# A change to a kernel

A Trainium2 kernel in raw Bass. Each change is traced through the code before it is run; then its result is given, and at the end why.

## The inputs

From the reference program:

~~~python
D_MODEL = 1024
BATCH = 1
SEQ = 128
DEPTH = 2
DEC_BATCH = 1
DEC_SEQ = 128
PAST_LEN = 128
GRID_W = 64
BR_WIDTH = 512
N_BRANCH = 3
RET_HEADS = 4
RET_DK = BR_WIDTH // RET_HEADS
RET_DV = BR_WIDTH // RET_HEADS
RET_CHUNK = 128
NA_HEADS = 4
NA_HD = BR_WIDTH // NA_HEADS
NA_ROWS = 8
NA_COLS = 16
NA_QBLOCK = 16
NA_KBLOCK = 32
CTX_QBLOCK = 128
HG_HEADS = 4
HG_DK = BR_WIDTH // HG_HEADS
HG_DV = BR_WIDTH // HG_HEADS
HG_CHUNK = 32
ROPE_BASE = 10000.0
D_FF = 2816
N_EXPERTS = 8
TOP_K = 2
N_DENSE = (DEPTH + 1) // 2
N_MOE = DEPTH // 2
N_MOD = 6
EPS = 1e-6
F_MIN = 1e-30
NEG_INF = -1e30
D_IN = 12 * BR_WIDTH + N_BRANCH * D_MODEL
SPLITS = [BR_WIDTH * i for i in range(1, 13)]
F32 = jnp.float32
kernel_name = 'hybrid_prefix_diffusion_trunk_step'
_drawn_inputs = setup_inputs
def setup_inputs(seed: int = 0) -> dict:
    key = jax.random.key(seed)
    ks = jax.random.split(key, 24)
    D, W = D_MODEL, BR_WIDTH
    def n(k, shape, s):
        return s * jax.random.normal(k, shape, F32)
    hh = jnp.arange(RET_HEADS, dtype=F32)
    gamma_logit = jnp.log1p(-(2.0 ** (-5.0 - hh))) + (5.0 + hh) * jnp.log(2.0)
    return {
        'x_prompt': n(ks[0], (BATCH, SEQ, D), 1.0),
        'x_sample': n(ks[1], (DEC_BATCH, DEC_SEQ, D), 1.0),
        'c': n(ks[2], (DEC_BATCH, D), 1.0),
        'cache_na_k': n(ks[3], (DEC_BATCH, DEPTH, PAST_LEN, NA_HEADS, NA_HD), 1.0),
        'cache_na_v': n(ks[4], (DEC_BATCH, DEPTH, PAST_LEN, NA_HEADS, NA_HD), 1.0),
        'state_ret': n(ks[5], (DEC_BATCH, DEPTH, 2, RET_HEADS, RET_DK, RET_DV), 1.0),
        'state_hgrn': n(ks[6], (DEC_BATCH, DEPTH, 2, HG_HEADS, HG_DK, HG_DV), 0.5),
        'c_ctx': n(ks[7], (D,), 1.0),
        'w_mod': n(ks[8], (DEPTH, D, N_MOD * D), 0.5 * D ** -0.5),
        'b_mod': n(ks[9], (DEPTH, N_MOD * D), 0.02),
        'norm_g': 1.0 + n(ks[10], (DEPTH, 4, D), 0.02),
        'w_in': n(ks[11], (DEPTH, D, D_IN), D ** -0.5),
        'ret_decay': gamma_logit + n(ks[12], (DEPTH, 2, RET_HEADS), 0.1),
        'na_rpb': n(ks[13], (DEPTH, NA_HEADS, 2 * NA_ROWS - 1, 2 * NA_COLS - 1), 0.1),
        'hg_lb': n(ks[14], (DEPTH, 2, HG_HEADS * HG_DK), 0.1),
        'hg_norm': 1.0 + n(ks[15], (DEPTH, HG_HEADS * HG_DV), 0.02),
        'w_br': n(ks[16], (DEPTH, N_BRANCH, W, D), W ** -0.5),
        'w_o': n(ks[17], (DEPTH, D, D), D ** -0.5),
        'w_ffn_gu': n(ks[18], (N_DENSE, D, 2 * D_FF), D ** -0.5),
        'w_ffn_down': n(ks[19], (N_DENSE, D_FF, D), D_FF ** -0.5),
        'w_router': n(ks[20], (N_MOE, D, N_EXPERTS), D ** -0.5),
        'w_exp_gu': n(ks[21], (N_MOE, N_EXPERTS, D, 2 * D_FF), D ** -0.5),
        'w_exp_down': n(ks[22], (N_MOE, N_EXPERTS, D_FF, D), D_FF ** -0.5),
    }
def setup_inputs(seed=0):
    import zlib
    import numpy as np
    out = dict(_drawn_inputs(seed))
    spreads = {}
    factors = {}
    for name, (base, spread) in spreads.items():
        noise = np.random.default_rng([zlib.crc32(name.encode()), seed]).standard_normal(out[name].shape)
        drawn = base * np.exp(spread * noise) if base else spread * noise
        out[name] = jnp.asarray(drawn.astype(out[name].dtype))
    for name, factor in factors.items():
        out[name] = (out[name] * factor).astype(out[name].dtype)
    return out
~~~

## The kernel

This version passes the check below. Parts that the changes do not touch are left out, as marked.

~~~python
from contextlib import ExitStack
import numpy as np
import concourse.bass as bass
from concourse import mybir
F32 = mybir.dt.float32
R32 = mybir.dt.float32r
I32 = mybir.dt.int32
U32 = mybir.dt.uint32
ALU = mybir.AluOpType
ACT = mybir.ActivationFunctionType
AX_X = mybir.AxisListType.X
P = 128
D = 1024
KD = D // P
W = 512
H = 4
HD = W // H
L = 2
E = 8
# ... lines 20 to 24 left out
GRID_W, NA_COLS = 64, 16
EPS, F_MIN = 1e-6, 1e-30
SLOTS = 3
SLAB = KD * 2 * FS + 2 * D
UNIT = 2048
NPART = SLAB // UNIT
NLEV = 7
CONST_W = {"ident": P, "cos": HD, "sin": HD, "above": P, "below": P, "mask_above": P, "mask_below": P,
           "ramp_up": P, "ramp_down": P, "window": P, "iota": 2 * P, "half": 2, "age": 2, "before": P, "ones": P}
# ... lines 34 to 38 left out
NCONST = _at
BR_AFTER = {13: 0, 15: 1, 17: 2}
STAGED = [0, 1, 4, 5, 7, 8, 9]
NSLAB_MOD = 12
MOD_FIRST = 4
# ... lines 44 to 50 stand in the diff
        slabs = [("mod", n // NSLAB_MOD, n % NSLAB_MOD) for n in range(L * NSLAB_MOD)]
    for j in range(NWIN):
        slabs.append(("win", l, j))
        if j in BR_AFTER:
            slabs.append(("br", l, BR_AFTER[j]))
    return slabs + [("wo", l, 0), ("skip", l, 0), ("wo", l, 1)] + [("skip", l, 1)] * (l == L - 1)
MIX_SLABS = [[key for key in layer_slabs(l) if key[0] in ("win", "br", "wo")] for l in range(L)]
MIX_UNITS = 2 * len(MIX_SLABS[0])
STEP = {key[0:1] + key[2:]: c for c, key in enumerate(MIX_SLABS[0])}
def ring_plan():
    uses, before, at, plan = [0] * SLOTS, [None] * SLOTS, 0, {}
    for l in range(L):
# ... lines 63 to 65 left out
        for key in todo:
            s = at % SLOTS
            at += 1
            if key[0] != "skip":
                plan[key] = (s, uses[s], before[s])
                uses[s] += key[0] != "ffn"
                before[s] = key
    assert at % SLOTS == 0
    return plan, before
def program(nc, x, c_t, b_mod_t, norm_t, lb_t, decay, hgn, rpb, cache_kt, cache_v, s_ret, s_hg, router, consts, levels,
            w_mod, w_in, w_br, w_o, w_ff, y, new_k, new_v, new_ret, new_hg):
    plan, before0 = ring_plan()
    per_expert = [len(range(s, NFS, SLOTS)) for s in range(SLOTS)]
    with ExitStack() as ctx:
        def sb(name, width, dt=F32):
            return ctx.enter_context(nc.sbuf_tensor(name, [P, width], dt))[:, :]
        def sem(name):
            return ctx.enter_context(nc.semaphore(name))
        def shared(whole, parts):
            with ExitStack() as first:
                a = [first.enter_context(nc.sbuf_tensor(n, [P, w], F32))[:, :] for n, w in whole]
            return a, [sb(n, w, R32) for n, w in parts]
        rings = [shared([(f"ring{s}", SLAB)], [(f"ring_lo{s}", SLAB)]) for s in range(SLOTS)]
        ring, ring_lo = [r[0][0] for r in rings], [r[1][0] for r in rings]
        x_sb = sb("x_sb", 2 * D).rearrange("p (g c) -> p g c", g=2)
        gkt = "p (g k t) -> p g k t"
        h_hi, h_lo = (sb(n, 2 * D, R32).rearrange(gkt, g=2, k=KD) for n in ("h_hi", "h_lo"))
        wide = sb("wide", 2 * D)
        xn = wide.rearrange("p (g c) -> p g c", g=2)
        stage = wide.rearrange("p (b g c) -> p b g c", b=2, g=2)
        merged = xn
        h32 = wide.rearrange(gkt, g=2, k=KD)
        (rv_hi, rg_hg), (w_hi0,) = shared([("rv_hi", 2 * W), ("rg_hg", 2 * W)], [("w_hi0", UNIT)])
        w_hi1 = sb("w_hi1", UNIT, R32)
        bt_hi, bt_lo = (v.rearrange("p (g k t) -> p g k t", g=2, k=4) for v in (w_hi1[:, 0:D], w_hi1[:, D:2 * D]))
        (nv, state_out), (w_hi2,) = shared([("nv", 2 * W), ("state_out", 2 * W)], [("w_hi2", UNIT)])
        w_hi = [w_hi0, w_hi1, w_hi2]
        m_hi = [r[:, 2 * UNIT:3 * UNIT] for r in ring_lo]
        rv_hi = rv_hi.rearrange("p (g c) -> p g c", g=2)
        rg_hg = rg_hg.rearrange("p (g c) -> p g c", g=2)
        nv = nv.rearrange("p (g c) -> p g c", g=2)
        gate = sb("gate", 2 * D)
        gates = gate.rearrange("p (g c) -> p g c", g=2)
# ... lines 109 to 115 stand in the diff
        kdec = u1[:, 2 * D:3 * D].rearrange("p (d c) -> p d c", d=2)
        ratt = u1[:, 3 * D:4 * D].rearrange(ght, g=2, h=H)
        qdec = u1[:, 4 * D:5 * D].rearrange("p (d h t) -> p d h t", d=2, h=H)
        rope = u1[:, 5 * D:6 * D].rearrange("p (b c) -> p b c", b=2)
        nqT, nkT = (u2[:, i * D:(i + 1) * D].rearrange(ght, g=2, h=H) for i in (0, 1))
        lg1 = u2[:, 2 * D:3 * D].rearrange("p (h s t) -> p h s t", h=H, s=2)
        lg0 = u2[:, 3 * D:3 * D + W].rearrange("p (h t) -> p h t", h=H)
        pT0 = u2[:, 3 * D + W:4 * D].rearrange("p (h t) -> p h t", h=H)
        pT1 = u2[:, 4 * D:5 * D].rearrange("p (s h t) -> p s h t", s=2, h=H)
        hq, f_pre, f_suf, k_f, k_b, f_sufx = (u1[:, i * D:(i + 1) * D] for i in range(6))
        b_prex, q_lev, k_lev = (u2[:, i * D:(i + 1) * D] for i in range(3))
        hatt = u2[:, 4 * D:5 * D]
        act_s = u[:, 0:2 * W].rearrange("p (t c) -> p t c", t=2)[:, :, 0:FS]
        act_v = u[:, D:2 * D].rearrange("p (b t c) -> p b t c", b=2, t=2)
        act_hi, act_lo = (v.rearrange("p (t j m) -> p t j m", t=2, j=2) for v in (act_hi, act_lo))
        e_out = u[:, 3 * D:11 * D]
        br_ = sb("br", 2 * D)
# ... lines 133 to 138 left out
        state0 = sb("state0", 2 * W).rearrange("p (d h c) -> p d h c", d=2, h=H)
        cache = sb("cache", 2 * W)
        ckT = cache[:, 0:W].rearrange("p (h t) -> p h t", h=H)
        cv = cache[:, W:2 * W]
        over_out = cache
        level_mask = sb("level_mask", 8 * P, I32).rearrange("p (v t) -> p v t", v=8)
        con = sb("con", NCONST)
        hgn_sb = sb("hgn_sb", W)
        rout_w = sb("rout_w", KD * E).rearrange("p (k e) -> p k e", k=KD)
        cond = sb("cond", KD * 2).rearrange("p (k g) -> p k g", k=KD)
# ... lines 149 to 155 stand in the diff
        lbw = sb("lbw", 6 * 8).rearrange("p (n c) -> p n c", n=6)
        lb = sb("lb", L * 8).rearrange("p (l n) -> p l n", l=L)
        olb = sb("olb", L * 8).rearrange("p (l n) -> p l n", l=L)
        dec = sb("dec", L * 8)
        lgw = sb("lgw", 2 * L * 8).rearrange("p (n c) -> p n c", n=2)
        lg = sb("lg", L * 8).rearrange("p (l d h) -> p l d h", l=L, d=2)
        kd = sb("kd", L * 8).rearrange("p (l d h) -> p l d h", l=L, d=2)
# ... lines 163 to 181 left out
        count = sb("count", E, I32)
        r1 = sb("r1", 2 * E).rearrange("p (g e) -> p g e", g=2)
        ps = ctx.enter_context(nc.psum_tensor("ps", [P, 8, 512], F32))
# ... lines 185 to 190 left out
        slab_in = [sem(f"slab_in{s}") for s in range(SLOTS)]
        part_in = [[sem(f"part{p}_in{s}") for s in range(SLOTS)] for p in range(NPART)]
# ... lines 193 to 202 left out
        cond_ready = sem("cond_ready")
# ... lines 204 to 209 left out
        declog_ready = sem("declog_ready")
        lg_ready = sem("lg_ready")
        kdx_ready = sem("kdx_ready")
        kdexp_ready = sem("kdexp_ready")
# ... lines 214 to 219 stand in the diff
        mod_rest = sem("mod_rest_ready")
        mod_ready = sem("mod_ready")
        sq_ready = sem("sq_ready")
        ms_ready = sem("ms_ready")
# ... lines 224 to 265 left out
        mix_hi = sem("mix_hi_ready")
        mix_lo = sem("mix_lo_ready")
        mix_half = sem("mix_half_used")
# ... lines 269 to 328 left out
        def released(key):
            kind, l, i = key
            return {"mod": (mod_done, NSLAB_MOD * l + i + 1), "win": (win_done, NWIN * l + i + 1),
                    "br": (pr_done, 6 * l + 2 * i + 2), "wo": (wo_done, 2 * l + i + 1),
                    "ffn": (down_done, i + 1)}[kind]
# ... lines 334 to 340 stand in the diff
        part_used = (gua_done, gu_done, down_done)
        def part_loaded(p, e, i):
            return part_in[p][i % SLOTS], e * (16 * per_expert[i % SLOTS]) + 16 * (i // SLOTS + 1)
        @block.sync
        def _(sp):
            source = {"win": w_in, "br": w_br, "wo": w_o, "ffn": w_ff}
            def load(key):
                s, _, before = plan[key]
                if before is not None and before[0] != "ffn":
                    sp.wait_ge(*released(before))
                if key[0] == "ffn":
                    if before[0] == "ffn":
                        load_parts(0, key[2], before[2] + 1)
                    else:
                        load_parts(0, key[2], None, 0, NPART - 1)
                        if key[2] == SLOTS - 1:
# ... lines 357 to 360 left out
                src = w_mod[key[1] * NSLAB_MOD + key[2]] if key[0] == "mod" else source[key[0]][key[1], key[2]]
                sp.dma_start(ring[s][:, 0:src.shape[1]], src).then_inc(slab_in[s], 16)
            def last_parts(l, n):
                sp.wait_ge(wo_done, 2 * l + 2)
                for i in range(SLOTS):
                    load_parts(n, i, None, NPART - 1, NPART)
            def load_parts(n, i, used, first=0, end=NPART):
                for p in range(first, end):
                    if used is not None:
                        sp.wait_ge(part_used[p], used)
                    part = slice(p * UNIT, (p + 1) * UNIT)
                    sp.dma_start(ring[i % SLOTS][:, part], w_ff[n, i][:, part]).then_inc(part_in[p][i % SLOTS], 16)
            for l in range(L):
                slabs = layer_slabs(l)
                if l == 0:
                    for s in range(SLOTS):
                        load(slabs[s])
                    with sp.Fori(1, MOD_TURNS) as t:
                        for s in range(SLOTS):
                            sp.wait_ge(mod_done, t * SLOTS + (s - SLOTS + 1))
                            sp.dma_start(ring[s][:, 0:KD * 512], w_mod[t * SLOTS + s]).then_inc(slab_in[s], 16)
                    slabs = slabs[MOD_TURNS * SLOTS:]
                for key in slabs:
                    if key[0] != "skip":
                        load(key)
# ... lines 386 to 388 left out
            for s in range(SLOTS):
# ... lines 390 to 392 left out
            def rest_of(e):
                for i in range(SLOTS, NFS):
                    load_parts(e + 1, i, e * NFS + (NFS + i - SLOTS + 1))
            with sp.Fori(0, E - 1) as e:
                rest_of(e)
                for s in range(SLOTS):
                    load_parts(e + 2, s, e * NFS + (NFS + max(i for i in range(NFS) if i % SLOTS == s) + 1))
            rest_of(E - 1)
            for q in (s_kout, s_vout, s_srout, s_shout):
                sp.wait_ge(q, 16 * L)
            sp.wait_ge(s_yout, 16)
        @block.gpsimd
        def _(pool):
            pool.dma_start(cond, c_t).then_inc(s_cond, 16)
# ... lines 407 to 410 left out
            def power(out, in_, done, n):
                pool.tensor_tensor(out, in_, con_("half")[:, 0:1].broadcast_to([P, n]), ALU.pow).then_inc(done, 1)
            for l in range(L):
# ... lines 414 to 453 left out
            pool.wait_ge(x_new, 2 * L)
            pool.dma_start(y, x_sb).then_inc(s_yout, 16)
        @block.scalar
        def _(act):
            A = nc.scalar.activation
            chain = [0]
            def pair(v):
                return v.rearrange("p (b c) -> p b c", b=2)
            def link(ins):
                chain[0] += 1
                ins.then_inc(act_step, 1)
# ... lines 465 to 471 stand in the diff
            act.wait_ge(decabs_ready, 1)
            link(A(lgw[:, 0, :], lgw[:, 0, :], ACT.Exp, scale=-1.0))
            A(lgw[:, 0, :], lgw[:, 0, :], ACT.Ln, bias=con_("ones")[:, 0:1]).then_inc(declog_ready, 1)
            act.wait_ge(kdx_ready, 1)
            A(kd, kd, ACT.Exp).then_inc(kdexp_ready, 1)
            def squares_x(l, n):
                if n == 0 and l == 0:
                    act.wait_ge(s_x, 16)
                else:
                    act.wait_ge(x_new, 2 * l + (n == 2))
# ... lines 482 to 491 stand in the diff
                    act.wait_ge(xt_done, w + g + 1)
                    for k in range(4, KD):
                        m = 0 if n == 0 else 3
                        ins = A(h32[:, g, k, :], ps[:, 5 + 2 * g, (k - 4) * P:(k - 3) * P], ACT.Identity,
                                scale=modc[:, m + 1, k, g:g + 1], bias=modc[:, m, k, g:g + 1])
                    ins.then_inc(ht_act, 1)
            def post_norm(l, n, src):
                for g in range(2):
                    ins = A(xn[:, g, :], src[g], ACT.Square, accum_out=ss[:, g:g + 1])
                ins.then_inc(sq_ready, 1)
                act.wait_ge(rs_ready, 4 * l + n + 1)
                for g in range(2):
                    ins = A(xn[:, g, :], src[g], ACT.Copy, scale=rs[:, g:g + 1])
                ins.then_inc(post_read, 1)
            def softmax(l, lgt, off, done, ready):
                act.wait_ge(done, l + 1)
                for h in range(H):
                    v = lgt[:, h] if off else lgt[:, h, :]
                    v = v.rearrange("p s t -> p (s t)") if off else v
                    ins = A(v, v, ACT.Exp, bias=negmax[:, off + h:off + h + 1],
                            accum_out=psums[:, off + h:off + h + 1])
                ins.then_inc(ready, 1)
            def panel(l, j):
                act.wait_ge(win_done, NWIN * l + j + 1)
                func = ACT.Copy
                if j in STAGED:
# ... lines 518 to 525 left out
                    if j == 7:
                        func = ACT.Silu
                elif j in (2, 10):
                    dst = [rv_hi[:, g, :] for g in range(2)]
                elif j in (3, 11):
# ... lines 531 to 533 left out
                    func = ACT.Silu
# ... lines 535 to 546 left out
                for g in range(2):
                    ins = A(dst[g], ps[:, 2 * (j % 2) + g, :], func)
                ins.then_inc(win_read, 1)
            def input_hi(l, n):
                for g in range(2):
                    act.wait_ge(ht_dve, 4 * l + n + g + 1)
                    act.wait_ge(ht_act, 4 * l + n + g + 1)
                    A(h_hi[:, g], h32[:, g], ACT.Copy).then_inc(h_hi_ready, 1)
            def mix_split(l, m):
                if m >= MIX_UNITS:
                    return
                key, half, b, count = mix_unit(l, m)
                s, u, _ = plan[key]
                act.wait_ge(slab_in[s], 16 * (u + 1))
                if m >= SLOTS:
# ... lines 562 to 567 stand in the diff
                A(bt_hi.rearrange("p g k t -> p g (k t)"), ps[:, bank:bank + 2, :], ACT.Copy).then_inc(brt_hi, 1)
            def split(p, e, i, count):
                act.wait_ge(*part_loaded(p, e, i))
                if count is not None:
                    act.wait_ge(part_used[p], count)
                A(w_hi[p], ring[i % SLOTS][:, p * UNIT:(p + 1) * UNIT], ACT.Copy).then_inc(hi_ready[p], 1)
            def gather_hi(e):
                act.wait_ge(gather_done, e + 1)
                for b in range(2):
                    A(h_hi[:, 0, 4 * b:4 * b + 4, :].rearrange("p k m -> p (k m)"), ps[:, 2 + b, :], ACT.Copy)\
                        .then_inc(gather_read_act, 1)
            def ffn(tiles, e, last, first=False):
                base = e * NFS
                for i in range(NFS):
# ... lines 582 to 585 left out
                    if not (i == 0 and first):
                        act.wait_ge(act_ready, base + i)
                    A(act_s[:, 0:tiles, :], ps[:, 4:4 + tiles, 0:FS], ACT.Silu).then_inc(sil_ready, 1)
# ... lines 589 to 593 left out
                    A(act_hi[:, 0:tiles].rearrange("p t j m -> p t (j m)"), ps[:, 6:6 + tiles, 0:FS], ACT.Copy)\
                        .then_inc(acth_ready, 1)
                    split(2, e, i, None if i == 0 and first else base + i)
# ... lines 597 to 602 left out
            def expert(e, last):
                base = e * NFS + NFS
                rows_out = e_out[:, bass.ds(e * D, D)].rearrange("p (b c) -> p b c", b=2)
                def read_sums():
                    act.wait_ge(down_done, base + NFS)
                    A(rows_out, ps[:, 0:2, :], ACT.Copy).then_inc(acc_read, 1)
                n = act.value_load(count[0:1, bass.ds(e, 1)])
                with act.If(n > P):
                    act.wait_ge(over_gather_done, e + 1)
                    A(h_hi[:, 1].rearrange("p (b k) m -> p b (k m)", b=2), ps[:, 4:6, :], ACT.Copy)
                    A(weighT[:, 0], ps[:, 6, 0:2 * P].rearrange("p (g m) -> p g m", g=2), ACT.Copy).then_inc(over_read_act, 1)
                    ffn(2, e + 1, last)
                    read_sums()
                    A(pair(over_out), ps[:, 2:4, :], ACT.Copy).then_inc(over_acc_read, 1)
                    if not last:
                        gather_hi(e + 1)
                with act.Else():
                    act.sem_inc(over_read_act, 1)
                    act.sem_inc(over_acc_read, 1)
                    ffn(1, e + 1, last)
# ... lines 623 to 628 stand in the diff
                for d in range(2):
                    for h in range(H):
                        A(ratt[:, d, h, :], con_(("above", "below")[d]), ACT.Exp, scale=lg[:, l, d, h:h + 1])
                        ins = A(q_dec[:, d, h, :], con_(("ramp_up", "ramp_down")[d]), ACT.Exp,
                                scale=lg[:, l, d, h:h + 1])
                ins.then_inc(exps_ready, 1)
# ... lines 635 to 645 stand in the diff
                    mix_split(l, m)
                for j in range(NWIN):
                    c = STEP["win", j]
                    mix_split(l, 2 * c + 3)
# ... lines 650 to 658 left out
                    if j == 6:
# ... lines 660 to 662 left out
                        A(state_out.rearrange("p (b c) -> p b c", b=2), ps[:, 4:6, :], ACT.Copy).then_inc(rst_read, 1)
# ... lines 664 to 667 left out
                    if j in (9, 10):
# ... lines 669 to 671 left out
                        A(dst, ps[:, 6:8, :], ACT.Sigmoid).then_inc(t_read_act, 1)
                act.wait_ge(ho_done, l + 1)
                for g in range(2):
                    for h in range(H):
                        ins = A(f_pre[:, (4 * g + h) * HD:(4 * g + h + 1) * HD], ps[:, 6 + g, h * HD:(h + 1) * HD], ACT.Square,
# ... lines 677 to 679 left out
                A(q_lev.rearrange("p (b c) -> p b c", b=2), ps[:, 4:6, :], ACT.Copy).then_inc(ks_read, 1)
                act.wait_ge(hst_done, l + 1)
                act.wait_ge(s_srout, 16 * (l + 1))
                A(state_out.rearrange("p (b c) -> p b c", b=2), ps[:, 4:6, :], ACT.Copy).then_inc(hst_read, 1)
                branch_hi(l, 2, 6)
                mix_split(l, MIX_UNITS - 3)
                for g in range(2):
                    act.wait_ge(mt_done, 2 * l + g + 1)
                    A(h_hi[:, g].rearrange("p (b k) t -> p b (k t)", b=2), ps[:, 4 + 2 * g:6 + 2 * g, :], ACT.Copy)\
                        .then_inc(mt_hi, 1)
                mix_split(l, MIX_UNITS - 2)
                mix_split(l, MIX_UNITS - 1)
# ... lines 692 to 706 left out
                else:
                    act.wait_ge(rdiff_ready, 1)
                    A(rw[:, :, 1:2], rw[:, :, 1:2], ACT.Exp).then_inc(rexp_ready, 1)
# ... lines 710 to 715 left out
                    for e in range(E):
                        act.wait_ge(weigh_done, e + 1)
                        A(weighT[:, e % 2], ps[:, 4 + e % 2, 0:2 * P].rearrange("p (g m) -> p g m", g=2), ACT.Copy)\
                            .then_inc(weigh_read, 1)
                    act.wait_ge(y_ready, 1)
                    post_norm(l, 3, [ff_y[:, g, :] for g in range(2)])
# ... lines 722 to 739 stand in the diff
                for c in range(4):
                    ins = nc.tensor.transpose(ps[:, 2 + part, c * height:(c + 1) * height],
                                              mod_rows[0:height, part, c * P:(c + 1) * P], ident[0:height, 0:height])
                ins.then_inc(mod_turned, 1)
            def turn_rows(l, n):
                w = 4 * l + 2 * (n == 2)
                for g in range(2):
                    pe.wait_ge(xn_ready, w + g + 1)
                    for k in range(KD):
# ... lines 749 to 751 left out
            def product(out, a_hi, a_lo, b_hi, b_lo, start, stop):
                mm(out, a_hi, b_lo, start=start, stop=False, skip_group_check=True)
                mm(out, a_lo, b_hi, start=False, stop=False, skip_group_check=True)
                return mm(out, a_hi, b_hi, start=False, stop=stop, skip_group_check=True)
            def unit(l, step, half, blocks):
                key, half, b, count = mix_unit(l, 2 * step + half)
                pe.wait_ge(mix_lo, count + 1)
# ... lines 759 to 764 stand in the diff
                if j >= 14:
                    pe.wait_ge(pr_read, 6 * l + j - 13)
                if j == 0:
                    pe.wait_ge(h_hi_ready, input_count(l, 0, 1))
# ... lines 769 to 771 left out
                for half in range(2):
                    hi, lo = unit(l, STEP["win", j], half, 4)
                    for g in range(2):
                        for k in range(4):
                            ins = product(ps[:, 2 * (j % 2) + g, :], h_hi[:, g, 4 * half + k, :], h_lo[:, g, 4 * half + k, :],
                                          hi[:, k, :], lo[:, k, :], half == 0 and k == 0, half == 1 and k == 3)
                    ins.then_inc((mix_half, win_done)[half], 1)
# ... lines 779 to 797 left out
            def level(l, v):
# ... lines 799 to 804 left out
                for u in range(8):
                    ins = mm(ps[:, 6 + u // 4, (u % 4) * P:(u % 4 + 1) * P], k_lev[:, u * P:(u + 1) * P],
                             q[:, u * P:(u + 1) * P], start=True, stop=True)
                ins.then_inc(lev_done, 1)
            def project(l, n):
# ... lines 810 to 812 left out
                for part in range(2):
                    hi, lo = unit(l, STEP["br", n], part, 2)
                    for half in range(2):
                        cols = slice(half * 512, (half + 1) * 512)
                        for g in range(2):
                            for k in range(2):
                                ins = product(ps[:, 2 * half + g, :], bt_hi[:, g, 2 * part + k, :], bt_lo[:, g, 2 * part + k, :],
                                              hi[:, k, cols], lo[:, k, cols], part == 0 and k == 0, part == 1 and k == 1)
                        if part == 1:
                            ins.then_inc(pr_done, 1)
                    if part == 0:
                        ins.then_inc(mix_half, 1)
            def turn_merged(l):
                pe.wait_ge(merged_ready, l + 1)
                pe.wait_ge(hst_read, l + 1)
                for g in range(2):
                    for k in range(KD):
# ... lines 830 to 832 left out
            def output(l):
# ... lines 834 to 836 left out
                for half in range(2):
                    for part in range(2):
                        hi, lo = unit(l, STEP["wo", half], part, 4)
# ... lines 840 to 843 left out
                        ins.then_inc((mix_half, wo_done)[part], 1)
# ... lines 845 to 933 left out
            def pieces(l, j):
# ... lines 935 to 963 left out
                if j == 7:
# ... lines 965 to 967 left out
                    for s, keys in ((0, nkT[:, 1]), (1, ckT)):
                        for h in range(H):
                            ins = mm(ps[:, 4 + s, h * P:(h + 1) * P], nqT[:, 1, h, :], keys[:, h, :], start=True, stop=True)
                    ins.then_inc(na1_done, 1)
                if j == 8:
                    pe.wait_ge(na1_read, l + 1)
                    for h in range(H):
                        ins = mm(ps[:, 4, h * P:(h + 1) * P], nqT[:, 0, h, :], nkT[:, 0, h, :], start=True, stop=True)
# ... lines 976 to 989 left out
                if j == 11:
                    pe.wait_ge(pt0_read, l + 1)
                    for h in range(H):
                        hc = slice(h * HD, (h + 1) * HD)
                        mm(ps[:, 4, hc], pT0[:, h, :], nv[:, 0, hc], start=True, stop=True)
                    for h in range(H):
                        hc = slice(h * HD, (h + 1) * HD)
                        mm(ps[:, 5, hc], pT1[:, 0, h, :], nv[:, 1, hc], start=True, stop=False)
                        ins = mm(ps[:, 5, hc], pT1[:, 1, h, :], cv[:, hc], start=False, stop=True)
# ... lines 999 to 1014 left out
            def recurrence_out(l):
# ... lines 1016 to 1018 left out
                for g in range(2):
                    for h in range(H):
                        hc = slice(h * HD, (h + 1) * HD)
                        u = 4 * g + h
                        ins = mm(ps[:, 6 + g, hc], hatt[:, u * P:(u + 1) * P], rv_hi[:, g, hc], start=True, stop=(g == 0))
                        if g:
                            mm(ps[:, 7, hc], q_lev[:, hc], state0[:, 0, h, :], start=False, stop=False)
                            ins = mm(ps[:, 7, hc], q_lev[:, W + h * HD:W + (h + 1) * HD], state0[:, 1, h, :],
# ... lines 1027 to 1029 left out
                for d in range(2):
                    for h in range(H):
                        a = d * W + h * HD
# ... lines 1033 to 1035 left out
                for d in range(2):
                    for h in range(H):
                        hc = slice(h * HD, (h + 1) * HD)
                        ins = mm(ps[:, 4 + d, hc], q_lev[:, d * W + h * HD:d * W + (h + 1) * HD], rv_hi[:, 0, hc],
                                 start=True, stop=True)
# ... lines 1041 to 1050 stand in the diff
                    turn_rows(l, 0)
                for j in range(NWIN):
                    panel(l, j)
                    pieces(l, j)
                    if j in BR_AFTER:
# ... lines 1056 to 1068 left out
                else:
                    for g in range(2):
                        for k in range(KD):
                            ins = mm(ps[:, 0, g * E:(g + 1) * E], h32[:, g, k, :], rout_w[:, k, :], start=(k == 0), stop=(k == KD - 1))
                    ins.then_inc(rlog_done, 1)
                    for g in range(2):
                        for k in range(KD):
# ... lines 1076 to 1078 left out
                    mm(ps[:, 0, 0:E], con_("before"), sel[:, 0, :], start=True, stop=True)
                    mm(ps[:, 0, E:2 * E], con_("before"), sel[:, 1, :], start=True, stop=False)
                    mm(ps[:, 0, E:2 * E], con_("ones"), sel[:, 0, :], start=False, stop=True)
                    for g in range(2):
                        ins = mm(ps[:, 0, 2 * E:3 * E], con_("ones"), sel[:, g, :], start=(g == 0), stop=(g == 1))
# ... lines 1084 to 1091 left out
                    for e in range(E + 1):
# ... lines 1093 to 1099 left out
                        if e:
                            pe.wait_ge(weigh_read, e)
                            for g in range(2):
                                for half in range(2):
                                    a = (e - 1) * D + half * 512
                                    ins = mm(ps[:, 2 * g + half, :], weighT[:, (e - 1) % 2, g, :], e_out[:, a:a + 512],
                                             start=(e == 1), stop=(e == E), skip_group_check=True)
# ... lines 1107 to 1109 left out
        def _(dve):
            V = nc.vector
            chain = [0]
            def link(ins):
                chain[0] += 1
                ins.then_inc(dve_step, 1)
                dve.wait_ge(dve_step, chain[0])
# ... lines 1117 to 1123 stand in the diff
            V.tensor_tensor(lbw[:, 2, :], lbr[:, 1, :], lbw[:, 0, :], ALU.subtract).then_inc(lbsub_ready, 1)
            dve.wait_ge(lbexp_ready, 1)
            link(V.tensor_tensor(lbw[:, 3, :], lbw[:, 1, :], lbw[:, 2, :], ALU.add))
            link(V.reciprocal(lbw[:, 4, :], lbw[:, 3, :]))
            link(V.tensor_tensor(lbw[:, 1:3, :], lbw[:, 1:3, :], lbw[:, 4, :].unsqueeze(1).broadcast_to([P, 2, 8]), ALU.mult))
            V.tensor_tensor(lb[:, 0, :], lbw[:, 1, :], lbw[:, 1, :], ALU.subtract)
            link(V.tensor_tensor(lbw[:, 5, :], lbw[:, 1, :], lbw[:, 2, :], ALU.add))
            link(V.tensor_tensor(lb[:, 1, :], lbw[:, 5, :], lbw[:, 1, :], ALU.subtract))
# ... lines 1132 to 1135 left out
            own(V.scalar_tensor_tensor(lgf, dec, 0.0, lgw[:, 0, :], ALU.min, ALU.subtract), lg_ready, 1)
# ... lines 1137 to 1141 left out
            def mean_square(l, n):
                dve.wait_ge(sq_ready, 4 * l + n + 1)
                V.tensor_scalar(ms, ss[:, 0:2], 1.0 / D, EPS, ALU.mult, ALU.add).then_inc(ms_ready, 1)
# ... lines 1145 to 1157 left out
            def read_mod(part):
                slabs = MOD_GROUPS[part]
                dve.wait_ge(mod_turned, part + 1)
                return V.tensor_copy(mod_raw[:, 8 * slabs[0]:8 * slabs[-1] + 8].rearrange("p (n c g) -> p n c g", c=4, g=2),
                                     ps[:, 2 + part, 0:8 * len(slabs)].rearrange("p (c n g) -> p n c g", c=4, g=2))
            def modulation(l, first, end, raw, done, value):
                blocks = slice(first * KD, end * KD)
                link(V.tensor_tensor(modc.rearrange("p m k g -> p (m k) g")[:, blocks], raw.rearrange("p (n g) -> p n g", g=2),
                                     bm[:, l, blocks].unsqueeze(2).broadcast_to([P, (end - first) * KD, 2]), ALU.add))
                for m, n in ((1, 0), (4, 2)):
                    if first <= m < end:
                        ins = V.scalar_tensor_tensor(modc[:, m], modc[:, m], 1.0,
                                                     ng[:, l, n, :].unsqueeze(2).broadcast_to([P, KD, 2]), ALU.add, ALU.mult)
                for m, n in ((2, 1), (5, 3)):
                    if first <= m < end:
                        ins = V.tensor_tensor(modc[:, m], modc[:, m], ng[:, l, n, :].unsqueeze(2).broadcast_to([P, KD, 2]), ALU.mult)
                own(ins, done, value)
            def rotate(l, q):
# ... lines 1176 to 1188 left out
                link(ins)
# ... lines 1190 to 1279 left out
            def heads_turned(l, n, bank):
                dve.wait_ge(brt_hi, 3 * l + n + 1)
                V.tensor_tensor(bt_lo.rearrange("p g k t -> p g (k t)"), ps[:, bank:bank + 2, :],
                                bt_hi.bitcast(F32).rearrange("p g k t -> p g (k t)"), ALU.subtract).then_inc(brt_read, 1)
            def input_lo(l, n):
                for g in range(2):
                    dve.wait_ge(h_hi_ready, input_count(l, n, g))
                    V.tensor_tensor(h_lo[:, g], h32[:, g], h_hi.bitcast(F32)[:, g], ALU.subtract).then_inc(h_lo_ready, 1)
            def mix_split(l, m):
                key, half, b, count = mix_unit(l, m)
                s = plan[key][0]
                dve.wait_ge(mix_hi, count + 1)
                part = slice(half * UNIT, (half + 1) * UNIT)
                V.tensor_tensor(ring_lo[s][:, part], ring[s][:, part], m_hi[b].bitcast(F32), ALU.subtract).then_inc(mix_lo, 1)
# ... lines 1294 to 1296 left out
            def gated(l, n):
# ... lines 1298 to 1300 left out
                for half in range(2):
                    dve.wait_ge(pr_done, 6 * l + 2 * n + half + 1)
# ... lines 1303 to 1313 left out
            def recurrence_keys(l):
# ... lines 1315 to 1318 left out
                V.tensor_tensor(k_lev[:, W:2 * W], k_b[:, 0:W], b_prex[:, 0:W], ALU.mult).then_inc(qk_end, 1)
# ... lines 1320 to 1339 left out
            def split(p, i, count):
                dve.wait_ge(hi_ready[p], count + 1)
                part = slice(p * UNIT, (p + 1) * UNIT)
# ... lines 1343 to 1355 left out
            def ffn(tiles, base, last, next_tokens=None):
                for i in range(NFS):
# ... lines 1358 to 1368 left out
                    V.tensor_tensor(act_lo[:, 0:tiles].rearrange("p t j m -> p t (j m)"), ps[:, 6:6 + tiles, 0:FS],
                                    act_hi.bitcast(F32)[:, 0:tiles].rearrange("p t j m -> p t (j m)"), ALU.subtract)\
                        .then_inc(actT_ready, 1)
                    split(2, i, base + i)
            def routing():
                dve.wait_ge(rlog_done, 1)
                own(V.tensor_copy(rl.rearrange("p g e -> p (g e)"), ps[:, 0, 0:2 * E]), rcopy_ready, 1)
                for g in range(2):
                    ins = V.max(rmax[:, g, :], rl[:, g, :])
                link(ins)
                for g in range(2):
                    ins = V.max_index(ridx[:, g, :], rmax[:, g, :], rl[:, g, :])
                V.tensor_tensor(rw[:, :, 1:2], rmax[:, :, 1:2], rmax[:, :, 0:1], ALU.subtract).then_inc(rdiff_ready, 1)
                dve.wait_ge(rdiff_ready, 1)
                link(V.tensor_copy(rif, ridx))
# ... lines 1384 to 1387 left out
                link(ins)
                own(V.tensor_tensor(sel, sel, r1, ALU.add), sel_ready, 1)
# ... lines 1390 to 1392 left out
                link(V.tensor_scalar(rw[:, :, 2:3], rw[:, :, 1:2], 1.0, None, ALU.add))
                link(V.reciprocal(rw[:, :, 3:4], rw[:, :, 2:3]))
                link(V.tensor_tensor(rw[:, :, 4:5], rw[:, :, 1:2], rw[:, :, 3:4], ALU.mult))
# ... lines 1396 to 1398 left out
                link(ins)
                V.tensor_tensor(rgate, rgate, r1, ALU.add)
                dve.wait_ge(place_done, 1)
                link(V.scalar_tensor_tensor(place, ps[:, 0, 0:2 * E].rearrange("p (g e) -> p g e", g=2), 1.0, sel,
                                            ALU.add, ALU.mult))
                V.tensor_scalar(place, place, -1.0, None, ALU.add)
                own(V.tensor_copy(count, ps[:, 0, 2 * E:3 * E]), place_ready, 1)
            def expert(e, base, last):
# ... lines 1407 to 1409 left out
                n = dve.value_load(count[0:1, one])
                with dve.If(n > P):
# ... lines 1412 to 1417 left out
                    V.tensor_tensor(h_lo[:, 1].rearrange("p (b k) m -> p b (k m)", b=2), ps[:, 4:6, :],
                                    h_hi.bitcast(F32)[:, 1].rearrange("p (b k) m -> p b (k m)", b=2), ALU.subtract)\
# ... lines 1420 to 1427 left out
                with dve.Else():
                    dve.sem_inc(over_pick_ready, 1)
                    dve.sem_inc(over_read_dve, 1)
                    dve.sem_inc(over_sum_read, 1)
# ... lines 1432 to 1437 stand in the diff
                link(ins)
                V.tensor_tensor(decays, ratt[:, 0], ratt[:, 1], ALU.add)
                dve.wait_ge(s_bias, 16 * (l + 1))
                link(V.tensor_tensor(bias, bias, con_("window").unsqueeze(1).broadcast_to([P, H, P]), ALU.add))
                if l:
                    mix_split(l, 0)
                rows(l, 0)
# ... lines 1445 to 1456 stand in the diff
                for m in range(1, SLOTS):
                    mix_split(l, m)
                ahead(l, "win", 0)
                rotate(l, 0)
                ahead(l, "win", 1)
                turned(l, 0, pair(u1[:, 0:D]))
                rotate(l, 1)
                ahead(l, "win", 2)
                turned(l, 1, pair(u1[:, D:2 * D]))
# ... lines 1466 to 1471 left out
                turned(l, 2, pair(u2[:, 0:D]))
                ahead(l, "win", 6)
                turned(l, 3, pair(u2[:, D:2 * D]))
# ... lines 1475 to 1521 left out
                mix_split(l, MIX_UNITS - 3)
# ... lines 1523 to 1600 left out
def _constants(rows):
# ... lines 1602 to 1609 left out
    first = np.clip(q - NA_COLS // 2, 0, GRID_W - NA_COLS)[:, None]
# ... lines 1611 to 1645 left out
~~~

## The check

Each version is built for the chip and then run in the instruction-level simulator with its race detector on. The run must end, and the outputs must be finite and agree with the reference within bounds. A version can fail by a data race, a semaphore race, a deadlock, NaN or inf, wrong values, a read of memory that it has not written, or a refusal by the build. The simulator fills memory that was never written with NaN and refuses most reads of bytes that still belong to an earlier tile.

## Change 1, to the kernel above

~~~diff
--- before.py
+++ after.py
@@ -44,7 +44,10 @@
 MOD_TURNS = L * NSLAB_MOD // SLOTS
 MOD_SPLIT = -(-MOD_FIRST // SLOTS) * SLOTS
 MOD_GROUPS = [range(0, MOD_SPLIT), range(MOD_SPLIT, L * NSLAB_MOD)]
-COND_PAD = 2 * max(len(r) for r in MOD_GROUPS) - 2
+MOD_CUTS = (2 * MOD_SPLIT + SLOTS, 2 * MOD_SPLIT + 6, 2 * MOD_SPLIT + 12, 2 * MOD_SPLIT + 24)
+MOD_UNITS = 2 * L * NSLAB_MOD
+COND_PAD = P - 2
+COND_W = 2 * COND_PAD + 2
 def layer_slabs(l):
     slabs = []
     if l == 0:
@@ -109,7 +112,8 @@
         q_dec = gate[:, 0:2 * W].rearrange("p (d h t) -> p d h t", d=2, h=H)
         decays = gate[:, 2 * W:3 * W].rearrange("p (h t) -> p h t", h=H)
         bias = gate[:, 3 * W:4 * W].rearrange("p (h t) -> p h t", h=H)
-        (u,), (_, act_hi, act_lo, _) = shared([("u", 11 * D)], [("u_head", 2 * D), ("act_hi", W), ("act_lo", W), ("u_tail", 8 * D)])
+        (u,), (_, act_hi, act_lo, u_tail) = shared([("u", 11 * D)], [("u_head", 2 * D), ("act_hi", W), ("act_lo", W), ("u_tail", 8 * D)])
+        cond_hi, cond_lo = (u_tail[:, a * D:a * D + KD * COND_W].rearrange("p (k c) -> p k c", k=KD) for a in (1, 3))
         u1, u2 = u[:, 0:6 * D], u[:, 6 * D:11 * D]
         ght = "p (g h t) -> p g h t"
         rqT, rkT = (u1[:, i * D:(i + 1) * D].rearrange(ght, g=2, h=H) for i in (0, 1))
@@ -149,7 +153,6 @@
         bm = sb("bm", L * NMOD).rearrange("p (l n) -> p l n", l=L)
         ng = sb("ng", L * 4 * KD).rearrange("p (l n k) -> p l n k", l=L, n=4)
         modc = sb("modc", NMOD * 2).rearrange("p (m k g) -> p m k g", m=6, k=KD)
-        cond_pad = sb("cond_pad", KD * (2 * COND_PAD + 2)).rearrange("p (k c) -> p k c", k=KD)
         mod_rows = sb("mod_rows", 2 * 512).rearrange("p (b c) -> p b c", b=2)
         mod_raw = sb("mod_raw", L * NMOD * 2)
         lbr = sb("lbr", L * 8).rearrange("p (l n) -> p l n", l=L)
@@ -214,6 +217,7 @@
         kd_ready = sem("kd_ready")
         mod_done = sem("mod_slab_done")
         pad_ready = sem("cond_pad_zero")
+        cond_lo_ready = sem("cond_lo_ready")
         mod_copied = sem("mod_rows_copied")
         mod_turned = sem("mod_rows_turned")
         mod_read = sem("mod_read")
@@ -334,7 +338,13 @@
         def input_count(l, n, g):
             return 4 * l + n + g + 1
         def mix_unit(l, m):
-            return MIX_SLABS[l][m // 2], m % 2, (MIX_UNITS * l + m) % SLOTS, MIX_UNITS * l + m
+            count = MOD_UNITS + MIX_UNITS * l + m
+            return MIX_SLABS[l][m // 2], m % 2, count % SLOTS, count
+        def mod_unit(m):
+            n = m // 2
+            return ("mod", n // NSLAB_MOD, n % NSLAB_MOD), m % 2, m % SLOTS, m
+        def mod_used(m):
+            return (mod_done if m % 2 else mix_half), m // 2 + 1
         def mix_used(l, m):
             key, half, _, count = mix_unit(l, m)
             return released(key) if half else (mix_half, count // 2 + 1)
@@ -465,7 +475,23 @@
                 act.wait_ge(act_step, chain[0])
             act.wait_ge(s_cond, 16)
             act.wait_ge(pad_ready, 1)
-            A(cond_pad[:, :, COND_PAD:COND_PAD + 2], cond, ACT.Silu).then_inc(cond_ready, 1)
+            link(A(cond, cond, ACT.Silu))
+            A(cond_hi[:, :, COND_PAD:COND_PAD + 2], cond, ACT.Copy).then_inc(cond_ready, 1)
+            def mod_split(first, end):
+                for m in range(first, end):
+                    (_, l, i), half, b, _ = mod_unit(m)
+                    s, u, _ = plan[("mod", l, i)]
+                    act.wait_ge(slab_in[s], 16 * (u + 1))
+                    if m >= SLOTS:
+                        act.wait_ge(*mod_used(m - SLOTS))
+                    A(m_hi[b], ring[s][:, half * UNIT:(half + 1) * UNIT], ACT.Copy).then_inc(mix_hi, 1)
+            def copy_mod(part):
+                slabs = MOD_GROUPS[part]
+                act.wait_ge(mod_done, slabs[-1] + 1)
+                A(mod_rows[0:2 * len(slabs), part, :], ps[0:2 * len(slabs), part, :], ACT.Copy).then_inc(mod_copied, 1)
+            mod_split(0, MOD_CUTS[0])
+            copy_mod(0)
+            mod_split(MOD_CUTS[0], MOD_CUTS[1])
             act.wait_ge(s_const, 16 * 7)
             act.wait_ge(lbsub_ready, 1)
             A(lbw[:, 1:3, :], lbw[:, 1:3, :], ACT.Exp).then_inc(lbexp_ready, 1)
@@ -482,10 +508,6 @@
                 for g in range(2):
                     ins = A(xn[:, g, :], x_sb[:, g, :], ACT.Square, accum_out=ss[:, g:g + 1])
                 ins.then_inc(sq_ready, 1)
-            def copy_mod(part):
-                slabs = MOD_GROUPS[part]
-                act.wait_ge(mod_done, slabs[-1] + 1)
-                A(mod_rows[0:2 * len(slabs), part, :], ps[0:2 * len(slabs), part, :], ACT.Copy).then_inc(mod_copied, 1)
             def turn_read(l, n):
                 w = 4 * l + 2 * (n == 2)
                 for g in range(2):
@@ -562,6 +584,8 @@
                     act.wait_ge(*mix_used(l, m - SLOTS))
                 elif l:
                     act.wait_ge(down_done, NFS)
+                else:
+                    act.wait_ge(*mod_used(MOD_UNITS - SLOTS + m))
                 A(m_hi[b], ring[s][:, half * UNIT:(half + 1) * UNIT], ACT.Copy).then_inc(mix_hi, 1)
             def branch_hi(l, n, bank):
                 act.wait_ge(brt_done, 3 * l + n + 1)
@@ -623,6 +647,8 @@
                     read_sums()
             for l in range(L):
                 squares_x(l, 0)
+                if l == 0:
+                    mod_split(MOD_CUTS[1], MOD_CUTS[2])
                 act.wait_ge(lg_ready, 1)
                 if l:
                     act.wait_ge(pr_read, 6 * l)
@@ -635,11 +661,12 @@
                 if l:
                     mix_split(l, 0)
                 else:
-                    copy_mod(0)
+                    mod_split(MOD_CUTS[2], MOD_CUTS[3])
                 act.wait_ge(mod_ready, l + 1)
                 turn_read(l, 0)
                 input_hi(l, 0)
                 if l == 0:
+                    mod_split(MOD_CUTS[3], MOD_UNITS)
                     mix_split(0, 0)
                     copy_mod(1)
                 for m in range(1, SLOTS):
@@ -722,18 +749,6 @@
         @block.tensor
         def _(pe):
             mm = nc.tensor.matmul
-            def modulate(part):
-                slabs = MOD_GROUPS[part]
-                height = 2 * len(slabs)
-                for i, n in enumerate(slabs):
-                    s, u, _ = plan[("mod", n // NSLAB_MOD, n % NSLAB_MOD)]
-                    pe.wait_ge(slab_in[s], 16 * (u + 1))
-                    w = ring[s][:, 0:KD * 512].rearrange("p (k c) -> p k c", k=KD)
-                    at = COND_PAD - 2 * i
-                    for k in range(KD):
-                        ins = mm(ps[0:height, part, :], cond_pad[:, k, at:at + height], w[:, k, :],
-                                 start=(i == 0 and k == 0), stop=(n == slabs[-1] and k == KD - 1), skip_group_check=True)
-                    ins.then_inc(mod_done, 1)
             def turn_mod(part):
                 height = 2 * len(MOD_GROUPS[part])
                 pe.wait_ge(mod_copied, part + 1)
@@ -759,6 +774,21 @@
                 pe.wait_ge(mix_hi, count + 1)
                 lo = ring_lo[plan[key][0]][:, half * UNIT:(half + 1) * UNIT]
                 return [v.rearrange("p (k c) -> p k c", k=blocks) for v in (m_hi[b], lo)]
+            def modulate(part, first, end):
+                slabs = MOD_GROUPS[part]
+                for n in range(first, end):
+                    at = COND_PAD - 2 * (n - slabs[0])
+                    for half in range(2):
+                        key, half, b, count = mod_unit(2 * n + half)
+                        pe.wait_ge(mix_lo, count + 1)
+                        pe.wait_ge(mix_hi, count + 1)
+                        hi, lo = (v.rearrange("p (k c) -> p k c", k=4)
+                                  for v in (m_hi[b], ring_lo[plan[key][0]][:, half * UNIT:(half + 1) * UNIT]))
+                        for k in range(4):
+                            ins = product(ps[:, part, :], cond_hi[:, 4 * half + k, at:at + P], cond_lo[:, 4 * half + k, at:at + P],
+                                          hi[:, k, :], lo[:, k, :], n == slabs[0] and half == 0 and k == 0,
+                                          n == slabs[-1] and half == 1 and k == 3)
+                        ins.then_inc((mix_half, mod_done)[half], 1)
             def panel(l, j):
                 if j >= 2:
                     pe.wait_ge(win_read, NWIN * l + j - 1)
@@ -1041,10 +1071,13 @@
                 ins.then_inc(hst_done, 1)
                 turn_heads(l, 2, br[:, 0], 6)
             pe.wait_ge(cond_ready, 1)
-            modulate(0)
+            pe.wait_ge(cond_lo_ready, 1)
+            modulate(0, 0, MOD_SPLIT)
+            modulate(1, MOD_SPLIT, MOD_SPLIT + 4)
+            turn_mod(0)
+            modulate(1, MOD_SPLIT + 4, MOD_SPLIT + 9)
             turn_rows(0, 0)
-            turn_mod(0)
-            modulate(1)
+            modulate(1, MOD_SPLIT + 9, L * NSLAB_MOD)
             turn_mod(1)
             for l in range(L):
                 if l:
@@ -1117,7 +1150,19 @@
             def own(ins, s, value):
                 ins.then_inc(s, 1)
                 dve.wait_ge(s, value)
-            V.memset(cond_pad, 0.0).then_inc(pad_ready, 1)
+            V.memset(cond_hi, 0.0)
+            own(V.memset(cond_lo, 0.0), pad_ready, 1)
+            dve.wait_ge(cond_ready, 1)
+            pair_at = slice(COND_PAD, COND_PAD + 2)
+            V.tensor_tensor(cond_lo[:, :, pair_at], cond, cond_hi.bitcast(F32)[:, :, pair_at], ALU.subtract).then_inc(cond_lo_ready, 1)
+            def mod_split(first, end):
+                for m in range(first, end):
+                    key, half, b, count = mod_unit(m)
+                    s = plan[key][0]
+                    dve.wait_ge(mix_hi, count + 1)
+                    part = slice(half * UNIT, (half + 1) * UNIT)
+                    V.tensor_tensor(ring_lo[s][:, part], ring[s][:, part], m_hi[b].bitcast(F32), ALU.subtract).then_inc(mix_lo, 1)
+            mod_split(0, MOD_CUTS[1])
             dve.wait_ge(s_const, 16 * 7)
             link(V.tensor_tensor(lbw[:, 0, :], lbr[:, 0, :], lbr[:, 1, :], ALU.max))
             V.tensor_tensor(lbw[:, 1, :], lbr[:, 0, :], lbw[:, 0, :], ALU.subtract)
@@ -1432,6 +1477,8 @@
                     ffn(1, base, last, None if last else lambda: gather_lo(e + 1))
             for l in range(L):
                 mean_square(l, 0)
+                if l == 0:
+                    mod_split(MOD_CUTS[1], MOD_CUTS[2])
                 dve.wait_ge(exps_ready, l + 1)
                 for d, name in ((0, "mask_above"), (1, "mask_below")):
                     ins = V.tensor_tensor(ratt[:, d], ratt[:, d], con_(name).unsqueeze(1).broadcast_to([P, H, P]), ALU.mult)
@@ -1445,12 +1492,14 @@
                 if l == 0:
                     link(read_mod(0))
                     modulation(0, 0, 2, mod_raw[:, 0:8 * MOD_FIRST], mod_ready, 1)
+                    mod_split(MOD_CUTS[2], MOD_CUTS[3])
                 else:
                     dve.wait_ge(mod_read, 1)
                     modulation(1, 0, 6, mod_raw[:, 2 * NMOD:4 * NMOD], mod_ready, 2)
                 turn_read(l, 0)
                 input_lo(l, 0)
                 if l == 0:
+                    mod_split(MOD_CUTS[3], MOD_UNITS)
                     mix_split(0, 0)
                     own(read_mod(1), mod_read, 1)
                     modulation(0, 2, 6, mod_raw[:, 8 * MOD_FIRST:2 * NMOD], mod_rest, 1)
~~~

### Trace

**Step 1. Hunks in order.**
- Constants: MOD_CUTS, MOD_UNITS, COND_PAD, COND_W.
- `u_tail` is named, and `cond_hi`/`cond_lo` are placed in it; `cond_pad` is removed.
- New semaphore `cond_lo_ready`.
- `mix_unit` is offset by MOD_UNITS; `mod_unit` and `mod_used` are new.
- Scalar: in-place Silu on `cond`, `cond_hi` write, `mod_split`, earlier `copy_mod(0)`; layer 0 mix units wait on `mod_used`; further `mod_split` calls.
- Tensor: old `modulate` is removed; the new one uses `product` on banks 0 and 1 and increments `mix_half`/`mod_done`; `turn_mod(0)` moves before `turn_rows`.
- Vector: two memsets, `cond_lo`, and `mod_split` calls at matching cuts.

**Step 2. Numbers.** L·NSLAB_MOD = 24, MOD_SPLIT = 6, groups 0..5 and 6..23, MOD_UNITS = 48, MOD_CUTS = (15, 18, 24, 36). COND_PAD = 126 and COND_W = 254, so KD·COND_W = 2032, within the 2048 columns between a = 1 and a = 3.

**Step 3. Column windows.** `at = COND_PAD - 2 * (n - slabs[0])`. For n = 6, at = 126 and the slice is 126:254, exactly COND_W. For n = 23, at = 92, slice 92:220. The pair at 126,127 lands on output rows 2(n − first): 0 and 34. `copy_mod(1)` reads 36 rows. The zero columns add zero elsewhere. `start` is set only at n == slabs[0], half 0, k 0, and `product` passes it only to its first matmul, so one group per bank holds. By the Trainium skill's PSUM page, the first matmul clears the bits of its bank and quadrants; here it covers all 128 rows, and the other group is in another bank.

**Step 4. Is every byte of the pads written before it is read?** `V.memset(cond_hi, 0.0)` then `own(V.memset(cond_lo, 0.0), pad_ready, 1)`. Vector is strict FIFO, so the second memset's completion follows the first's. Scalar waits `pad_ready`, links the Silu, then writes `cond_hi` and increments `cond_ready`. Vector waits `cond_ready` before reading `cond` and `cond_hi`. Tensor waits both `cond_ready` and `cond_lo_ready`. Closed. The memset output is fp32r; the skill states no bar on that for Vector, and other fp32r tiles are already Vector outputs.

**Step 5. What else lives under `cond_hi` and `cond_lo`?** `u_tail` starts at 2D + 2W = 3D of `u`. So `cond_hi` is u[4D:6D], over `qdec` and `rope`; `cond_lo` is u[6D:8D], over `nqT` and `nkT`. The early `ratt` write is u[3D:4D] and does not touch them. `rope` is Vector scratch: could `rotate(0, 0)` overwrite `cond_hi` while Tensor reads it? It follows `for m in range(1, SLOTS): mix_split(l, m)` and `ahead`; the body of `rotate` is left out. Its input is a projection panel, and Tensor issues panels after all `modulate` calls, with matmuls completing in program order. The printed order supplies that edge for any use of panel output; `turned` writes are later still.

**Step 6. Buffer reuse in the split.** Unit m uses `m_hi[m % 3]`, the third 2048-column part of ring m % 3; a modulation slab is KD·512 = 4096 wide, two parts, so the load never touches `m_hi`. Scalar at m = 3 waits `mod_used(0)` = mix_half ≥ 1; at m = 4, `mod_used(1)` = mod_done ≥ 1; at m = 47, `mod_used(44)` = mix_half ≥ 23. Tensor increments `mix_half` on half 0 and `mod_done` on half 1, so these match. Vector waits `mix_hi` ≥ count + 1 before replacing the ring part in place; Tensor waits `mix_lo`. The next load into that slot waits `mod_done`, after both halves' matmuls, so nothing is still reading.

**Step 7. Transition to mix units.** Count 48 gives b = 0. Unit 0 waits `mod_used(45)` = mod_done ≥ 23, unit 1 `mod_used(46)` = mix_half ≥ 24, unit 2 `mod_used(47)` = mod_done ≥ 24. Unit 3 waits mix_half ≥ 48//2 + 1 = 25, one above the 24 modulation halves. Layer 1 starts at 48 + 46 = 94; `count // 2 + 1` still agrees, since 46 is even. No count is off by one.

**Step 8. Do the interleavings deadlock?** Scalar and Vector both split 0..17 first. Scalar's `copy_mod(0)` after 15 units needs mod_done 6, that is units 0..11. Unit 17 needs unit 14 used, and Tensor has no other wait there. Then lower-bound and decay work proceeds; it needs no later unit in the printed lines. After the squares, both split 18..23. Unit 23 needs unit 20 used; Tensor reaches slab 10 after `turn_mod(0)`, whose `mod_copied` is already raised. Slabs 10..14 need units 20..29. Vector gives 24..29 after `rows`, `read_mod(0)` and `modulation`, whose `mod_turned` came after slab 9. Unit 33 needs unit 30 used, in slab 15, after `turn_rows(0, 0)`; that needs `xn_ready` from `rows`, already issued by Vector before the split of 24..35. Scalar's 24..35 precede its `mod_ready` wait, and Vector raises that before splitting. Units 36..47 follow `input_hi`/`input_lo`, whose transposes are complete. Last, `turn_mod(1)` needs `copy_mod(1)`, which follows `mix_split(0, 0)`: that needs mod_done 23 and slot 0's load after slab 21. No cycle.

**Step 9. Does moving `turn_mod(0)` lose the wait for `ident`?** Formerly `turn_rows` and its `xn_ready` came first. `mod_copied` is raised before Scalar's own `s_const` wait, so it does not help. But `modulate(1, MOD_SPLIT, MOD_SPLIT + 4)` comes first and waits `mix_lo` ≥ 20; Vector's unit 19 is in `mod_split(18, 24)`, after `dve.wait_ge(s_const, 16 * 7)`. The constants are therefore loaded, on the same wait that guards other `con` uses.

**Step 10. PSUM banks.** Scalar reads bank 0 while Tensor accumulates bank 1; transposes go to banks 2 and 3, and row transposes are read from 4 to 7. Panel 0 reuses banks 0 and 1 after `turn_mod(1)`, which waits `mod_copied` 2. Panel 1 writes banks 2 and 3; its unit 2 needs `mix_lo` 51, which Vector raises after `own(read_mod(1), mod_read, 1)`. No collision appears.

**Step 11. Operands.** `product` receives fp32r on both sides, 128 stationary columns, 512 moving columns. `cond_hi.bitcast(F32)` follows the form used for `h_hi`. `product` is defined before `modulate` is called. hi/lo splitting keeps accuracy.

**Step 12. Weighing.** No fault survives. The riskiest access is `turn_mod(0)` reading `ident` early, closed by the `mix_lo` wait of slab 9. Left over are the fp32r memset and the lines left out around `u`. The forecast is a pass.

Verdict before the run: it passes the check (chance of passing: 79 in 100).

### Result

The version was refused by the build.

~~~text
AssertionError: memset: ap has dtype dt.float32r, which MEMSET cannot write (the compiler back end fails NEFF generation with NCC_IXCG864, an ISA check); memset a float32 bitcast of the access pattern instead, ap.bitcast(dt.float32), which fills it with the constant's float32 bits (a float32r matmul truncates the low 12 mantissa bits of whatever the tile holds)
  line 1687, in kernel: program(nc, *args)
  line 1142, in program: @block.vector
  line 1153, in _: V.memset(cond_hi, 0.0)
~~~

## Trying a fix

The build stops in the Vector block at `V.memset(cond_hi, 0.0)`: MEMSET cannot write `dt.float32r`. The type comes from the change's own placement. `u_tail` is a part of `shared`, whose parts are made with `R32`, and `cond_hi` and `cond_lo` are rearranged slices of it. The removed `cond_pad` came from `sb` with its default `F32`, so its memset was legal. Step 4 noticed the fp32r output and let it pass because Vector already writes such tiles, but those writes are `tensor_tensor`. The next line, `own(V.memset(cond_lo, 0.0), pad_ready, 1)`, has the same slip behind the first. A repair can zero the same bytes through a float32 view. Retyping the tiles instead would take away the float32r operands that `product` multiplies.

~~~diff
--- before.py
+++ after.py
@@ -1151,6 +1151,6 @@
                 ins.then_inc(s, 1)
                 dve.wait_ge(s, value)
-            V.memset(cond_hi, 0.0)
-            own(V.memset(cond_lo, 0.0), pad_ready, 1)
+            V.memset(cond_hi.bitcast(F32), 0.0)
+            own(V.memset(cond_lo.bitcast(F32), 0.0), pad_ready, 1)
             dve.wait_ge(cond_ready, 1)
             pair_at = slice(COND_PAD, COND_PAD + 2)
~~~

Both memsets now write float32, the form the message asks for, over the same 2032 columns each; zero survives the truncation of low mantissa bits. The view `cond_hi.bitcast(F32)` is already used for the subtraction. `pad_ready` and every count stay as they were. The remaining risk is a second fault hidden by the early refusal: a left-out early use of `u`, or an order in the interleaved splits. The counts traced hold, so a pass is likelier. Chance of passing: 80 in 100.

The patched version passed the check.

The run confirms that the check accepts both memsets as float32 views over tiles that `product` still reads as float32r. The two lines were patched together, so the run does not show that the second alone would be refused. The patched version was not run on a chip. The patch cures the fault for the check: it adds no wait and gives up no part of the change. No other printed line memsets a float32r tile.

## Why change 1 failed

The rule that decides the case comes from the build's message: a memset may not have a float32r output, while a float32 view of the same bytes may be filled. Before the change the pad was a float32 tile of its own, so its memset already had a legal output dtype. Nothing else protected it: the order of the writes and the `pad_ready` wait have no bearing on an operand's dtype.

On a chip. The build refuses this version, so no program exists and nothing reaches a chip.

The trace in hindsight. Step 4 went wrong. It reached the exact lines, saw that the memset output is fp32r, and closed a question of legality on the absence of a known bar. It then compared different instructions: in the printed passing code the Vector engine's float32r outputs, such as `h_lo`, `bt_lo` and `ring_lo`, are written by `V.tensor_tensor`. Setting the old `cond_pad` dtype beside the new one would have shown a memset on float32r with no precedent in the printed code, and a reason to lower the forecast.

Step 11 checked the operands of `product` and the bitcast, but not the memset, although that same bitcast form was the cure. Step 12 named the fp32r memset as left over and still ranked the early `ident` read as the riskiest access. Its sentence "No fault survives." is false. The counts in steps 2, 3 and 6 to 9 hold on recount, and the patched version passed without altering any of them.

To carry over. When a change places a buffer in a float32r tile, check every instruction that writes it by opcode: a memset that was legal on float32 is refused on float32r, even where `tensor_tensor` outputs are accepted; a float32 bitcast of the same bytes is the form to give it.
